# A change to a kernel

A Trainium2 kernel in raw Bass. Each change is traced through the code before it is run; then its result is given, and at the end why.

## The inputs

From the reference program:

~~~python
D_MODEL = 2048
BATCH = 1
SEQ = 256
DEPTH = 1
PLE_DIM = 256
EPS = 1e-6
GM_CHUNK = 128
GM_GROUP_DIM = 128
GM_GROUPS = D_MODEL // 256
GM_WIDTH = GM_GROUPS * GM_GROUP_DIM
DN_HEAD_DIM = 128
DN_HEADS = D_MODEL // DN_HEAD_DIM
DN_WIDTH = DN_HEADS * DN_HEAD_DIM
DN_CONV = 4
DN_CHUNK = 64
D_FF = ((-(-(8 * D_MODEL) // 3) + 255) // 256) * 256
IN_SIZES = (2 * GM_WIDTH, 3 * DN_WIDTH, DN_WIDTH, DN_HEADS, DN_HEADS, 2 * D_MODEL)
IN_WIDTH = sum(IN_SIZES)
IN_SPLIT_POINTS = tuple(int(c) for c in np.cumsum(IN_SIZES)[:-1])
kernel_name = "hybrid_gmlp_gated_deltanet_block"
~~~

The reference program's inputs, by name, type and shape:

~~~text
x: float32 [1, 256, 2048]
p: float32 [1, 1, 256, 256]
norm_mix: float32 [1, 2048]
w_in: float32 [1, 2048, 14368]
gm_v_norm: float32 [1, 1024]
gm_w_s: float32 [1, 8, 128, 128]
gm_b_s: float32 [1, 8, 128]
dn_conv_w: float32 [1, 4, 6144]
dn_a_log: float32 [1, 16]
dn_dt_bias: float32 [1, 16]
dn_out_norm: float32 [1, 128]
w_branch_a: float32 [1, 1024, 2048]
w_branch_b: float32 [1, 2048, 2048]
w_out: float32 [1, 2048, 2048]
norm_ffn: float32 [1, 2048]
w_gate_up: float32 [1, 2048, 11264]
w_down: float32 [1, 5632, 2048]
ple_norm: float32 [1, 2048]
w_ple_gate: float32 [1, 2048, 2048]
w_ple_proj: float32 [1, 256, 2048]
norm_final: float32 [2048]
~~~

## The kernel

This version passes the check below. Parts that the changes do not touch are left out, as marked.

~~~python
import itertools
import numpy as np
import concourse.bass as bass
from concourse import mybir
F32 = mybir.dt.float32
F32R = mybir.dt.float32r
ACT = mybir.ActivationFunctionType
ALU = mybir.AluOpType
ds = bass.ds
P = 128
SEQ = 256
D = 2048
TILES = SEQ // P
KD = D // P
HEADS = 16
GROUP = 4
NGROUPS = HEADS // GROUP
# ... lines 18 to 24 left out
HALF_K = 4
WIDE_K = 2
RING = 4
# ... lines 28 to 42 left out
PLAN = [("v", 1, 2 * HWIDE, (1, 1)), ("qkvz", NGROUPS, GH, (4, 4)), ("u", 1, 4 * HID, (2, 2)),
        ("mix", NB // 2, 2 * MIX, (4, 4)), ("out", 2, 4 * HID, (2, 2)), ("ffn", FB // 2, 4 * HID, (2, 2)),
# ... lines 45 to 54 left out
for _name, _n, _low in (("qkvz", 8 * NGROUPS, 7 * NGROUPS), ("u", 4, 4), ("mix", 4 * NB, 4 * NB), ("ffn", 2 * FB, 2 * FB)):
# ... lines 56 to 62 left out
def build(nc, win, wba, wa, wb, wo, wgu, wd, wpg, wpp, xT_d, pT_d, cols_d, hv_d, gmw_d, gmb_d, fin_d, out_d):
    scratch_m = nc.dram_tensor("inv_in", (8, 4, 32, 32), F32, kind="Internal").ap()
    scratch_g = nc.dram_tensor("gate_rows", (HEADS, SEQ), F32, kind="Internal").ap()
# ... lines 66 to 73 left out
    def sem(name):
        return nc.alloc_semaphore(name)
# ... lines 76 to 78 left out
    xT = at("xT", [P, KD, SEQ], F32)
    ax = at("ax", [P, KD, 2, SEQ], F32R)
    ahi, alo = ax[:, :, 0], ax[:, :, 1]
    region = cursor[0]
    cursor[0] += 2 * KF * SEQ * 4
    def shared(name, shape, dt, kib):
        return at(name, shape, dt, offset=region + int(kib * 1024))
# ... lines 86 to 92 stand in the diff
    qkT = shared("qkT", [P, 8, P], F32, 50)
    inv = shared("inv", [P, 8, P], F32, 54)
    invT = shared("invT", [P, 8, P], F32, 58)
# ... lines 96 to 99 left out
    blk_xT = shared("blk_xT", [P, 8, 32], F32, 69)
    diagT = shared("diagT", [P, 8, 32], F32, 70)
    diag = shared("diag", [P, 8, 32], F32, 73)
# ... lines 103 to 109 stand in the diff
    uT = shared("uT", [P, GMT, SEQ], F32, 28)
    gb = shared("gb", [P, GROUP, SEQ], F32, 28)
    gmw = shared("gmw", [P, GMT, P], F32, 24)
    gmb = shared("gmb", [P, GMT, P], F32, 36)
    ytmp = shared("ytmp", [P, GMT, SEQ], F32, 16)
    wba_sb = shared("wba_sb", [P, KD, 48], F32, 62)
    wsp = shared("wsp", [P, KD, 112], F32R, 74)
    g1 = shared("g1", [48, SEQ], F32, 71)
    g2 = shared("g2", [48, SEQ], F32, 72)
    mask_m = shared("mask_m", [P, P], F32, 85)
    mask_q = shared("mask_q", [P, P], F32, 85.5)
    bg = shared("bg", [80, SEQ], F32, 86)
    ident = shared("ident", [P, P], F32, 87)
    ya = shared("ya", [P, GMT, 2, SEQ], F32R, 72)
    yahi, yalo = ya[:, :, 0], ya[:, :, 1]
    yb = shared("yb", [P, KD, 2, SEQ], F32R, 40)
    ybhi, yblo = yb[:, :, 0], yb[:, :, 1]
    mx = shared("mx", [P, KD, 2, SEQ], F32R, 0)
    mhi, mlo = mx[:, :, 0], mx[:, :, 1]
    fx = shared("fx", [P, KF, 2, SEQ], F32R, 0)
# ... lines 130 to 136 left out
    R = at("R", [P, SEQ], F32)
    Rt = at("Rt", [P, SEQ], F32)
    hv = at("hv", [48, 3], F32)
    tok = at("tok", [P, 5, TILES, HEADS], F32)
    length = at("length", [P, 3, 8], F32)
    kr = at("kr", [P, 4, TILES, GROUP], F32)
# ... lines 143 to 150 left out
    sqsum = at("sqsum", [P, 2, SEQ], F32)
    t = [at(f"t{n}", [P, GROUP, SEQ], F32) for n in range(3)]
# ... lines 153 to 156 left out
    pre = at("pre", [P, GROUP, SEQ + 4], F32)
    px = at("px", [P, PLE // P, 2, SEQ], F32R, offset=pre_at)
    phi, plo = px[:, :, 0], px[:, :, 1]
    acc = [nc.alloc_psum_tensor(f"acc{n}", [P, 2, WIDE], F32) for n in range(2)]
# ... lines 161 to 166 left out
    psv = [heads(x, SEQ) for x in psf]
    psq = [heads(x, P) for x in psf]
    raw_in = [sem(f"raw_in{n}") for n in range(RING)]
    hi_done, lo_done, half_used = sem("hi_done"), sem("lo_done"), sem("half_used")
# ... lines 171 to 179 left out
    ba_dve, ba_act, tok_T, tok_done = sem("ba_dve"), sem("ba_act"), sem("tok_T"), sem("tok_done")
    tok_eg = sem("tok_eg")
    low_taken, part_summed, pw_low = sem("low_taken"), sem("part_summed"), sem("pw_low")
# ... lines 183 to 190 stand in the diff
    m_stored, m_in, x_inv, x_stored, invT_placed, inv_zero = (sem("m_stored"), sem("m_in"), sem("x_inv"), sem("x_stored"),
                                                           sem("invT_placed"), sem("inv_zero"))
    exp_done, q_turned, q_summed = sem("exp_done"), sem("q_turned"), sem("q_summed")
    merge_out, merge_act, merge_dve = sem("merge_out"), sem("merge_act"), sem("merge_dve")
    delta_out, delta_act, delta_dve = sem("delta_out"), sem("delta_act"), sem("delta_dve")
    o_mean, o_root, o_turned, ps_free = sem("o_mean"), sem("o_root"), sem("o_turned"), sem("ps_free")
    o_squared, o_scaled, diagT_in, eye_made, diag_turned = sem("o_squared"), sem("o_scaled"), sem("diagT_in"), sem("eye_made"), sem("diag_turned")
# ... lines 198 to 215 left out
    def load_half(sp, src, row, h, n):
        if not (isinstance(h, int) and h < RING):
            sp.wait_ge(lo_done, h - RING + 1)
        sp.dma_start(raw[:, n % RING], src[ds(row, P), :].rearrange("p (k n) -> p k n", k=HALF_K)).then_inc(raw_in[n % RING], 16)
    def split_hi(act, phase, i, n):
        h, s = half_of(phase, i, n + LEAD), (n + LEAD) % RING
        if isinstance(h, int) and h >= TOTAL:
            return
        act.wait_ge(raw_in[s], i * (16 * PER[phase] // RING) + 16 * (H0[phase] // RING + (n + LEAD) // RING + 1))
        if not (isinstance(h, int) and h < RING):
            act.wait_ge(half_used, h - RING + 1)
        nc.scalar.activation(whi[:, s], raw[:, s], ACT.Copy).then_inc(hi_done, 1)
    def split_lo(dve, phase, i, n):
        h, s = half_of(phase, i, n + LEAD), (n + LEAD) % RING
        if isinstance(h, int) and h >= TOTAL:
# ... lines 231 to 241 left out
    def use_half(pe, phase, i, n, buf, first, last, h, x, rows=False, into=acc, low_first=False):
        s = n % RING
        if rows:
# ... lines 245 to 251 left out
            for kt in range(WIDE_K):
                for m in range(TILES):
                    mm = nc.tensor.matmul(into[buf][:, m], x[:, WIDE_K * h + kt, 0, m * P:(m + 1) * P], wlo_w[:, s, kt],
                                          start=False, stop=last and kt == WIDE_K - 1, skip_group_check=True)
        else:
            def high(begin, end):
                pe.wait_ge(hi_done, half_of(phase, i, n) + 1)
                for kt in range(HALF_K):
                    for m in range(2):
                        mm = times_high(acc[buf][:, m], s, kt, m, x, HALF_K * h + kt, begin and kt == 0, end and kt == HALF_K - 1)
                return mm
            def low(begin, end):
                pe.wait_ge(lo_done, half_of(phase, i, n) + 1)
                for kt in range(HALF_K):
                    for m in range(2):
                        mm = times_low(acc[buf][:, m], s, kt, m, x, HALF_K * h + kt, begin and kt == 0, end and kt == HALF_K - 1)
                return mm
            if low_first:
                low(first, False)
                mm = high(False, last)
            else:
                high(first, False)
                mm = low(False, last)
        mm.then_inc(half_used, 1)
    def use_pair(pe, phase, i, n, buf, first, last, h, x, low_first):
        def high(begin, end):
            for p in range(2):
                pe.wait_ge(hi_done, half_of(phase, i, n + p) + 1)
                for kt in range(HALF_K):
                    for m in range(2):
                        mm = times_high(acc[buf][:, m], (n + p) % RING, kt, m, x, HALF_K * (h + p) + kt,
                                        begin and p == 0 and kt == 0, end and p == 1 and kt == HALF_K - 1)
                if low_first:
                    mm.then_inc(half_used, 1)
        def low(begin, end):
            for p in range(2):
                pe.wait_ge(lo_done, half_of(phase, i, n + p) + 1)
                for kt in range(HALF_K):
                    for m in range(2):
                        mm = times_low(acc[buf][:, m], (n + p) % RING, kt, m, x, HALF_K * (h + p) + kt,
                                       begin and p == 0 and kt == 0, end and p == 1 and kt == HALF_K - 1)
                if not low_first:
                    mm.then_inc(half_used, 1)
# ... lines 295 to 317 left out
    def carry_wait(eng):
        eng.sem_inc(waits_carried, 1)
    def bc(ap, n):
        return ap.unsqueeze(2).to_broadcast([ap.shape[0], ap.shape[1], n])
# ... lines 322 to 328 left out
    with nc.Block() as block:
# ... lines 330 to 381 left out
        def _(pool):
# ... lines 383 to 401 left out
            g.memset(invT[:], 0.0).then_inc(inv_zero, 1)
# ... lines 403 to 407 left out
            for q in range(8):
                pool.wait_ge(x0_sq, q + 1)
                g.tensor_tensor(sqsum[:], sqsum[:], piece(t[1], q % 2), ALU.add).then_inc(sq_added, 1)
                pool.wait_ge(sq_added, q + 1)
            INV_STEPS = 63
            def invert(d, v):
                chain(g.tensor_copy(blk_x[:], blk_eye[:]), v + 1)
                pool.wait_ge(m_in, 64 * (d + 1))
                for j in range(31):
# ... lines 417 to 420 left out
                    chain(g.tensor_tensor(blk_x[:, j + 1:32, 0:c], blk_x[:, j + 1:32, 0:c], tmp, ALU.add), v + 3 + 2 * j)
                carry_wait(pool)
                g.tensor_copy(blk_xT[:], blk_x[:].rearrange("p i c -> p c i")).then_inc(x_inv, 1)
                pool.wait_ge(diagT_in, 16 * (d + 1))
                carry_wait(pool)
                for a in range(4):
                    g.tensor_copy(invT[32 * a:32 * a + 32, :, 32 * a:32 * a + 32], diagT[32 * a:32 * a + 32]).then_inc(invT_placed, 1)
                    pool.wait_ge(invT_placed, 4 * d + a + 1)
                    carry_wait(pool)
# ... lines 430 to 448 stand in the diff
            pool.dma_start(gmb[:].rearrange("p g n -> p (g n)"), gmb_d.to_broadcast([P, GM])).then_inc(gm_bias_in, 16)
            pool.wait_ge(gm_in, 16)
# ... lines 451 to 454 left out
            def residual(n):
# ... lines 456 to 459 left out
                with pool.Fori(0, 2) as i:
                    for q in range(4):
                        pool.wait_ge(s["sq"], 4 * i + q + 1)
                        g.tensor_tensor(sqsum[:], sqsum[:], piece(t[1], q % 2), ALU.add).then_inc(s["added"], 1)
# ... lines 464 to 487 left out
        def _(pe):
            mm = nc.tensor.matmul
            def gemm(phase, i, n0, halves, buf, use, x, rows=False, after=None, h0=0):
                acc_free(pe, phase, i, buf, use)
                for n in range(halves):
                    use_half(pe, phase, i, n0 + n, buf, n == 0, n == halves - 1, h0 + n, x, rows)
                    if after and n in after:
                        after[n]()
# ... lines 496 to 535 left out
            def turn_k(g):
                pe.wait_ge(conv_silu, 2 * g + 1)
# ... lines 538 to 540 left out
                last.then_inc(k_turned, 1)
            def turn_q(g):
                pe.wait_ge(conv_silu, 2 * g + 2)
                pe.wait_ge(ps_free, g + 1)
                for x in range(8):
                    last = nc.tensor.transpose(psq[0][:, x], tok_tile(conv[0], x // 2, x % 2), ident[:])
                last.then_inc(q_turned, 1)
            def gram_m(g):
# ... lines 549 to 552 left out
                pe.wait_ge(conv_silu, 2 * g + 1)
# ... lines 554 to 557 left out
            def gram_q(g):
                pe.wait_ge(conv_silu, 2 * g + 2)
                pe.wait_ge(negm_done, g + 1)
                for m in range(TILES):
                    for h in range(GROUP):
                        last = mm(psq[1][:, 4 * m + h], tok_tile(conv[1], h, m), tok_tile(conv[0], h, m), start=True, stop=True)
                last.then_inc(gram_q_out, 1)
            def transpose_v(d):
                pe.wait_ge(convv_silu, d + 1)
                pe.wait_ge(qkT_done, d + 1)
                for m in range(TILES):
                    for h in range(GROUP):
                        last = nc.tensor.transpose(psq[1][:, 4 * m + h], tok_tile(conv[2], h, m), ident[:])
                last.then_inc(vT_out, 1)
            PAIRS = ((0, 32), (64, 96))
            def merge32_a(d):
                pe.wait_ge(diagT_in, 16 * (d + 1))
                pe.wait_ge(q_meaned, d + 1)
                carry_wait(pe)
                for a, (top, low) in enumerate(PAIRS):
                    for x in range(8):
                        last = mm(ps[0][top:top + 32, a, 32 * x:32 * x + 32], negm[low:low + 32, x, top:top + 32],
                                  diagT[low:low + 32, x], start=True, stop=True)
                last.then_inc(merge_out, 1)
            def merge32_b(d):
# ... lines 583 to 585 left out
                carry_wait(pe)
                for a, (top, low) in enumerate(PAIRS):
                    for x in range(8):
                        last = mm(ps[1][top:top + 32, a, 32 * x:32 * x + 32], diag[top:top + 32, x],
                                  p32[top:top + 32, x], start=True, stop=True)
                for x in range(8):
                    last = mm(ps[1][32:64, 0, 256 + 32 * x:288 + 32 * x], p32[0:32, x], diag[0:32, x], start=True, stop=True)
                last.then_inc(merge_out, 1)
            def merge64_a(d):
# ... lines 595 to 597 left out
                carry_wait(pe)
                for x in range(8):
                    last = mm(ps[0][0:64, 0, 64 * x:64 * x + 64], negm[64:128, x, 0:64], invT[64:128, x, 64:128], start=True, stop=True)
                last.then_inc(merge_out, 1)
            def merge64_b(d):
                pe.wait_ge(merge_dve, 4 * d + 3)
                carry_wait(pe)
                for x in range(8):
                    last = mm(ps[0][0:64, 1, 64 * x:64 * x + 64], inv[0:64, x, 0:64], p64[:, x], start=True, stop=True)
                last.then_inc(merge_out, 1)
            def first_tile(d):
                pe.wait_ge(merge_dve, 4 * d + 4)
# ... lines 610 to 628 stand in the diff
                pe.wait_ge(qdec_done, d + 1)
                for h in range(GROUP):
                    mm(psq[1][:, 2 * h], qkT[:, h], vnew[:, h], start=True, stop=True)
                    mm(psq[1][:, 2 * h + 1], qkT[:, 4 + h], vnew[:, 4 + h], start=True, stop=False)
                    last = mm(psq[1][:, 2 * h + 1], qdec[:, h], state[:, h], start=False, stop=True)
                last.then_inc(delta_out, 1)
# ... lines 635 to 648 stand in the diff
                def put(n, f, *a):
                    if n0 <= n < n0 + width:
                        steps.setdefault(n - n0, []).append(lambda: f(*a))
# ... lines 652 to 654 left out
                if d is not None:
                    for n, f in FINISH.items():
                        put(n, f, d)
                if g is not None:
                    for n, f in (FIRST if isinstance(g, int) else START).items():
                        put(n, f, g)
                return steps
            def group(g, d):
                for p in range(8):
                    after = {n: (lambda fs: lambda: [f() for f in fs])(fs) for n, fs in stages(d, g, p * HID, HID).items()}
                    if p < 6:
                        gemm("qkvz", g, p * HID, HID, p % 2, p // 2, ax, after=after)
                    else:
                        gemm("qkvz", g, p * HID, HID, p % 2, p // 2, ax, rows=True, after=after, h0=(p - 6) * HID)
            gemm("v", 0, 0, HWIDE, 0, 0, ax, rows=True,
                 after={0: x_part(1), 1: x_part(2), 3: x_part(3), 5: x_part(4)})
            gemm("v", 0, HWIDE, HWIDE, 1, 0, ax, rows=True, after={1: first_sum, 3: r_columns, 4: beta_a})
            group(0, None)
            with pe.Fori(1, NGROUPS) as g:
                group(g, g - 1)
            def spatial():
                pe.wait_ge(v_normed, TILES)
                pe.wait_ge(gm_masked, 1)
                pe.wait_ge(delta_act, 3 * NGROUPS)
                for x in (4, 5, 6, 7, 0, 1, 2, 3):
                    if x == 0:
                        pe.wait_ge(ps_free, NGROUPS + 1)
                    for m in range(TILES):
                        last = mm(psv[x // 4][:, x % 4, m * P:(m + 1) * P], vg[:, m, x * P:(x + 1) * P], gmw[:, x], start=True, stop=True)
                last.then_inc(sv_out, 1)
            def last_steps(n0, width):
                return {n: (lambda fs: lambda: [f() for f in fs])(fs) for n, fs in stages(NGROUPS - 1, None, n0, width).items()}
            for p in range(4):
                gemm("u", 0, p * HID, HID, p % 2, p // 2, ax, after=last_steps(p * HID, HID))
            def operand_ready(done, last):
                return lambda: pe.wait_ge(done, last)
            def mix(i, after=None):
                for b in range(2):
                    if after and b == 0:
                        gemm("mix", i, MIX * b, HID, 0, 2 * b, ax, after=after)
                    else:
                        gemm_pairs("mix", i, MIX * b, HID, 0, 2 * b, ax)
                    gemm_pairs("mix", i, MIX * b + HID, HID, 1, 2 * b, ax)
                    if after and b == 0:
                        pe.wait_ge(ya_lo, 1)
                        gemm("mix", i, 2 * HID, HGM, 0, 1, ya, after={0: operand_ready(ya_lo, 2)})
                        pe.wait_ge(yb_lo, 1)
                        gemm("mix", i, 2 * HID + HGM, HID, 1, 1, yb, after={h: operand_ready(yb_lo, h + 2) for h in range(HID - 1)})
# ... lines 703 to 709 stand in the diff
            for b in range(4):
                gemm("out", 0, b * HID, HID, b % 2, b // 2, mx, after={2: operand_ready(mix_lo, 8)} if b == 0 else None)
            with pe.Fori(1, 2) as i:
# ... lines 713 to 717 left out
            def ple_sum():
# ... lines 719 to 721 left out
                for m in range(TILES):
                    for k in range(2):
                        last = mm(psf[0][:, m:m + 1], sqsum[:, k, m * P:(m + 1) * P], ones[:, 0:1], start=(k == 0), stop=(k == 1))
                last.then_inc(sq_summed, 1)
            def turn_x(part):
# ... lines 727 to 732 left out
                for m in range(TILES):
                    for k in range(8):
                        last = nc.tensor.transpose(psq[m][:, k], xT[:, 8 * part + k, m * P:(m + 1) * P], eye[:])
                last.then_inc(x_turned, 1)
            def narrow(n, k0, buf, m, begin, end):
                s = n % RING
                for kt in range(HALF_K):
# ... lines 740 to 742 left out
                    mm(o, xh, whi[:, s, kt], start=begin and kt == 0, stop=False, skip_group_check=True)
                    mm(o, xh, wlo[:, s, kt], start=False, stop=False, skip_group_check=True)
                    last = mm(o, xl, whi[:, s, kt], start=False, stop=end and kt == HALF_K - 1, skip_group_check=True)
# ... lines 746 to 748 left out
            for b in range(4):
                gemm("ffn", 0, b * HID, HID, b % 2, b // 2, ax, after=first.get(b))
# ... lines 751 to 788 left out
        def _(act):
# ... lines 790 to 803 left out
            def z_part(g):
                acc_full(act, "qkvz", g, 7 * HID)
                if not (isinstance(g, int) and g == 0):
                    act.wait_ge(o_scaled, g)
                    carry_wait(act)
# ... lines 809 to 814 left out
            def silu_z(g):
                act.wait_ge(part_summed, 8 * g + 8)
                carry_wait(act)
                for m in range(TILES):
                    f(zt[:, m], zt[:, m], ACT.Silu, scale=rcol[:, m:m + 1]).then_inc(z_silu, 1)
            def norm_o(d):
                act.wait_ge(o_turned, d + 1)
                f(oT[:, ds(GROUP * d, GROUP)], psv[0], ACT.Copy, scale=cols[:, C_DNO:C_DNO + 1]).then_inc(ps_free, 1)
# ... lines 823 to 837 left out
            def silu_qk(c, p, g):
                act.wait_ge(conv_done, 12 * g + 4 * (p + 1))
                f(conv[c][:], conv[c][:], ACT.Silu).then_inc(conv_silu, 1)
            def silu_k(g):
                silu_qk(1, 0, g)
            def square_k(g):
                act.wait_ge(k_turned, g + 1)
# ... lines 845 to 848 left out
            def silu_q(g):
                silu_qk(0, 1, g)
            def k_root(d):
                act.wait_ge(k_summed, 5 * d + 3)
                f(kr[:, 3], kr[:, 0], ACT.Sqrt).then_inc(k_rooted, 1)
            def g_exp(d):
                rows_in(act, d)
                f(vnew[:, 4:8], gb[:, :, P:SEQ], ACT.Exp).then_inc(exp_done, 1)
            def g_store(g):
                act.wait_ge(ba_dve, 7)
                carry_wait(act)
                act.dma_start(scratch_g, bg[32:48, :]).then_inc(g_stored, 16)
            def g_load(g):
                act.wait_ge(g_stored, 16)
                carry_wait(act)
                load_rows(act, 0, g_first_in)
            def decay_m(d):
                act.wait_ge(diff_done, 2 * d + 1)
                f(negm[:], negm[:], ACT.Exp, scale=-1.0).then_inc(decay_done, 1)
            def decay_q(d):
                act.wait_ge(diff_done, 2 * d + 2)
                f(qkT[:], qkT[:], ACT.Exp).then_inc(decay_done, 1)
            def silu_v(d):
                act.wait_ge(conv_done, 12 * d + 12)
                f(conv[2][:], conv[2][:], ACT.Silu).then_inc(convv_silu, 1)
            def copy_p32(d):
# ... lines 875 to 881 left out
            def copy_inv(d):
                act.wait_ge(merge_out, 4 * d + 2)
                f(inv[32:64, :, 0:32], heads(ps[1][32:64, 0, 256:512], 32), ACT.Copy).then_inc(merge_act, 1)
            def copy_v0(d):
                act.wait_ge(delta_out, 5 * d + 1)
                f(vnew[:, 0:4], psq[1][:, 0:4], ACT.Copy).then_inc(delta_act, 1)
            def copy_v1(d):
                act.wait_ge(delta_out, 5 * d + 4)
                f(vnew[:, 4:8], psq[0][:, 4:8], ACT.Copy).then_inc(delta_act, 1)
            def copy_o(d):
                act.wait_ge(delta_out, 5 * d + 5)
                f(t[2][:], psv[1], ACT.Copy).then_inc(delta_act, 1)
            def o_rt(d):
                act.wait_ge(o_mean, 3 * d + 3)
                f(length[:, 2], length[:, 2], ACT.Sqrt).then_inc(o_root, 1)
            def store_m(g):
                act.wait_ge(negm_done, g + 1)
                carry_wait(act)
# ... lines 900 to 902 left out
            def load_m(g):
                act.wait_ge(m_stored, 64 * (g + 1))
                carry_wait(act)
# ... lines 906 to 908 left out
            def store_x(d):
                act.wait_ge(x_inv, d + 1)
                carry_wait(act)
                for q in range(4):
                    act.dma_start(scratch_x[:, :, :, q].rearrange("x a c i -> (x a) c i"),
                                  blk_xT[32 * q:32 * q + 32]).then_inc(x_stored, 16)
            def load_diag(d):
# ... lines 916 to 924 stand in the diff
                f(wsp[:, :, 0:48], wba_sb[:], ACT.Copy).then_inc(wba_split, 1)
            def ba_part():
                act.wait_ge(ba_out, 1)
                f(g2[:], ps[1][64:112, 0, 0:SEQ], ACT.Copy).then_inc(ba_out, 1)
# ... lines 929 to 939 left out
            def tok_exp():
                act.wait_ge(tok_done, 2)
                f(tok[:, 3], tok[:, 1], ACT.Exp).then_inc(tok_eg, 1)
# ... lines 943 to 973 left out
            for n in range(GH):
# ... lines 975 to 990 left out
                for stage in START.get(n, ()):
                    stage(0)
            with act.Fori(1, NGROUPS) as g:
                for n in range(GH):
# ... lines 995 to 997 left out
                    for stage in START.get(n, ()) if n < 5 else ():
                        stage(g)
                    for stage in FINISH.get(n, ()):
                        stage(g - 1)
                    for stage in START.get(n, ()) if n >= 5 else ():
# ... lines 1003 to 1006 left out
            def yb_high(d):
                act.wait_ge(delta_out, 5 * NGROUPS)
                if d == NGROUPS - 1:
                    act.wait_ge(ps_free, NGROUPS + 1)
                f(ybhi[:, 4 * d:4 * d + 4], oT[:, 4 * d:4 * d + 4], ACT.Copy).then_inc(yb_hi, 1)
# ... lines 1012 to 1017 stand in the diff
                f(yahi[:, 4 * j:4 * j + 4], ytmp[:, 4 * j:4 * j + 4], ACT.Copy).then_inc(ya_hi, 1)
            for n in range(PER["u"]):
                if n == 0:
                    block_part(7, NGROUPS - 1)
# ... lines 1022 to 1024 left out
                for stage in FINISH.get(n, ()):
                    stage(NGROUPS - 1)
                if n in (4, 8, 12):
                    u_block(n // 4 - 1)
                if n == 14:
                    yb_high(0)
# ... lines 1031 to 1037 stand in the diff
                    for n in range(a, b):
                        split_hi(act, "mix", i, n)
                        for stage in extra.get(n, ()):
                            stage()
                for b in range(2):
                    for j in range(2):
                        split_mix(MIX * b + j * HID, MIX * b + (j + 1) * HID)
                        low_part("mix", i, MIX * b + (j + 1) * HID, j, piece(t[j], b))
                        act.wait_ge(gate_scaled, 4 * i + 2 * b + j + 1)
                        f(piece(t[j], b), piece(t[j], b), ACT.Sigmoid).then_inc(gate_sig, 1)
                    n = MIX * b + 2 * HID + HGM
                    split_mix(n - HGM, n)
                    low_part("mix", i, n, 0, piece(t[2], b))
                    split_mix(n, n + HID)
                    act.wait_ge(mix_prod, 6 * i + 3 * b + 1)
                    low_part("mix", i, n + HID, 1, piece(t[0], b))
                    act.wait_ge(mix_prod, 6 * i + 3 * b + 3)
                    f(tiles(mhi, 2 * i + b), piece(t[2], b), ACT.Copy).then_inc(mix_hi, 1)
            u_part(3)
            u_block(3)
            mix(0, YS)
            with act.Fori(1, NB // 2) as i:
                mix(i)
# ... lines 1061 to 1140 left out
        def _(dve):
# ... lines 1142 to 1145 left out
            def mean(n):
                dve.wait_ge(sq_summed, n + 1)
                v.tensor_scalar(Rt[:], psf[0][:, 0:SEQ], 1.0 / D, EPS, ALU.mult, ALU.add).then_inc(mean_inv, 1)
# ... lines 1149 to 1161 left out
            def sum_parts(phase, n, buf, dst):
                dve.wait_ge(low_taken, L0[phase] + n + 1)
                v.tensor_tensor(dst, accv[buf][:, :, 0], dst, ALU.add).then_inc(part_summed, 1)
                dve.wait_ge(part_summed, E0[phase] + n + 1)
                dve.sem_inc(acc_read[buf], 1)
            def evac(p, g):
# ... lines 1168 to 1172 left out
                elif p == 7:
                    acc_full(dve, "qkvz", g, 8 * HID)
                    v.tensor_tensor(zt, acc[buf][:], zt, ALU.add).then_inc(part_summed, 1)
                else:
                    dst = piece(pre, buf)[:, :, 4:]
                    dve.wait_ge(low_taken, 7 * g + p + 1)
                    v.tensor_tensor(dst, accv[buf][:, :, 0], dst, ALU.add).then_inc(part_summed, 1)
                dve.wait_ge(part_summed, 8 * g + p + 1)
                dve.sem_inc(acc_read[buf], 1)
                if p < 6:
# ... lines 1183 to 1188 stand in the diff
                        y = conv[c][:, h]
                        w = cols[:, ds(C_CONV + tap * 48 + c * HEADS + GROUP * g + h, 1)]
                        src = pre[:, h, 1 + tap:1 + tap + SEQ]
                        if tap == 0:
                            ins = v.tensor_scalar(y, src, w, None, ALU.mult)
                        else:
                            dve.wait_ge(conv_mac, 36 * g + 12 * p + 6 * pair + 2 * (tap - 1) + n + 1)
                            ins = v.scalar_tensor_tensor(y, src, w, y, ALU.mult, ALU.add)
# ... lines 1197 to 1201 left out
            def k_scale(g):
                dve.wait_ge(qk_sq, 2 * g + 1)
                x = kr[:, 0].rearrange("p m h -> p (m h)")
                v.tensor_reduce(x, t[1][:].rearrange("p h (m n) -> p (h m) n", n=P), mybir.AxisListType.X, ALU.add).then_inc(k_summed, 1)
                dve.wait_ge(k_summed, 5 * g + 1)
                v.tensor_scalar(x, x, EPS, None, ALU.add).then_inc(k_summed, 1)
                dve.wait_ge(k_summed, 5 * g + 2)
                v.reciprocal(x, x).then_inc(k_summed, 1)
# ... lines 1210 to 1218 stand in the diff
                v.tensor_reduce(x, t[0][:].rearrange("p h (m n) -> p (h m) n", n=P), mybir.AxisListType.X, ALU.add).then_inc(q_summed, 1)
                dve.wait_ge(q_summed, g + 1)
                v.tensor_scalar(x, x, EPS, P * EPS, ALU.add, ALU.mult).then_inc(q_meaned, 1)
            def decay_q(g):
                dve.wait_ge(conv_silu, 2 * g + 2)
                dve.wait_ge(exp_done, g + 1)
                v.tensor_tensor(qdec[:], conv[0][:, :, P:SEQ], vnew[:, 4:8, :], ALU.mult).then_inc(qdec_done, 1)
            def token(k, m, h, d):
                return tok[:, k, m, ds(GROUP * d + h, 1)]
            def tokens(k, m, d):
                return bc(tok[:, k, m, ds(GROUP * d, GROUP)], P)
            def diff_m(d):
                rows_in(dve, d)
                for m in range(TILES):
                    for h in range(GROUP):
# ... lines 1234 to 1236 left out
            def diff_q(d):
                for m in range(TILES):
                    for h in range(GROUP):
# ... lines 1240 to 1242 left out
            def make_negm(d):
                dve.wait_ge(gram_m_out, d + 1)
                dve.wait_ge(decay_done, 2 * d + 1)
                for m in range(TILES):
                    for h in range(GROUP):
                        x = v.scalar_tensor_tensor(negm[:, 4 * m + h], psq[1][:, 4 * m + h], kr[:, 1, m, h:h + 1], negm[:, 4 * m + h],
                                                   ALU.mult, ALU.mult)
                x.then_inc(negm_done, 1)
            def scale_v(d):
                dve.wait_ge(k_rooted, d + 1)
                v.tensor_tensor(kr[:, 3], kr[:, 3], tok[:, 0, :, ds(GROUP * d, GROUP)], ALU.mult).then_inc(v_weighed, 1)
                dve.wait_ge(vT_out, d + 1)
                dve.wait_ge(v_weighed, d + 1)
                for m in range(TILES):
                    v.tensor_tensor(vbeta[:, 4 * m:4 * m + 4], psq[1][:, 4 * m:4 * m + 4], bc(kr[:, 3, m], P), ALU.mult).then_inc(v_scaled, 1)
            def make_qkT(d):
                dve.wait_ge(gram_q_out, d + 1)
                dve.wait_ge(decay_done, 2 * d + 2)
                v.tensor_tensor(qkT[:], psq[1], qkT[:], ALU.mult).then_inc(qkT_done, 1)
# ... lines 1262 to 1264 left out
            def copy_invT32(d):
                dve.wait_ge(merge_out, 4 * d + 2)
                for a, (top, low) in enumerate(((0, 32), (64, 96))):
                    v.tensor_copy(invT[top:top + 32, :, low:low + 32], heads(ps[1][top:top + 32, a, 0:256], 32)).then_inc(merge_dve, 1)
            def copy_p64(d):
                dve.wait_ge(merge_out, 4 * d + 3)
                v.tensor_copy(p64[:], heads(ps[0][0:64, 0], 64)).then_inc(merge_dve, 1)
# ... lines 1272 to 1283 stand in the diff
                dve.wait_ge(o_mean, 3 * d + 1)
                v.scalar_tensor_tensor(length[:, 2], length[:, 2], 1.0 / P, length[:, 0], ALU.mult, ALU.add).then_inc(o_mean, 1)
                dve.wait_ge(o_mean, 3 * d + 2)
                v.reciprocal(length[:, 2], length[:, 2]).then_inc(o_mean, 1)
            def o_scale(d):
                dve.wait_ge(o_root, d + 1)
                dve.wait_ge(z_silu, 2 * d + 2)
                for h in range(GROUP):
                    for m in range(TILES):
                        o = t[2][:, h, m * P:(m + 1) * P]
                        x = v.scalar_tensor_tensor(o, o, length[:, 2, 2 * h + m:2 * h + m + 1], zt[:, m, h * P:(h + 1) * P],
# ... lines 1295 to 1302 stand in the diff
                if g is not None:
                    for stage in START.get(n, ()):
                        stage(g)
                if d is not None:
                    for stage in FINISH.get(n, ()):
# ... lines 1308 to 1310 left out
            def beta_a():
                dve.wait_ge(ba_out, 2)
                for q in range(2):
                    v.tensor_tensor(g1[:], ps[1][0:48, 0, q * SEQ:(q + 1) * SEQ], g1[:] if q else g2[:], ALU.add).then_inc(ba_out, 1)
# ... lines 1315 to 1317 left out
                v.tensor_scalar(g1[32:48, :], g1[32:48, :], hv[32:48, 0:1], None, ALU.add).then_inc(ba_dve, 1)
# ... lines 1319 to 1326 left out
            def sum_g():
                dve.wait_ge(ba_act, 4)
                v.scalar_tensor_tensor(g1[32:48, :], g1[32:48, :], 0.0, g2[32:48, :], ALU.max, ALU.add).then_inc(ba_dve, 1)
# ... lines 1330 to 1332 left out
                for m in range(TILES):
                    v.tensor_tensor_scan(bg[32:48, m * P:(m + 1) * P], ones[32:48, :], g2[32:48, m * P:(m + 1) * P], 0.0,
                                         ALU.mult, ALU.add).then_inc(ba_dve, 1)
            def tok_copy():
                dve.wait_ge(tok_T, 1)
                src = psf[1][:, 0:160].rearrange("p (m c) -> p m c", m=TILES)
                for k in (1, 0, 2):
                    v.tensor_copy(tok[:, k], src[:, :, 32 * k:32 * k + 16]).then_inc(tok_done, 1)
                dve.wait_ge(tok_done, 3)
                v.tensor_scalar(tok[:, 4], tok[:, 0], -1.0, None, ALU.mult).then_inc(tok_done, 1)
                dve.wait_ge(tok_eg, 1)
                v.tensor_tensor(tok[:, 3], tok[:, 3], tok[:, 0], ALU.mult).then_inc(tok_done, 1)
                dve.wait_ge(tok_done, 5)
                dve.sem_inc(ps_free, 1)
            def v_norm():
                dve.wait_ge(v_gelu, 8)
                v.tensor_tensor(vrms[:], vsum[:, 0], vsum[:, 1], ALU.add).then_inc(v_mean, 1)
                dve.wait_ge(v_mean, 1)
                v.tensor_scalar(vrms[:], vrms[:], 1.0 / GM, EPS, ALU.mult, ALU.add).then_inc(v_mean, 1)
# ... lines 1352 to 1382 left out
            with dve.Fori(1, NGROUPS) as g:
# ... lines 1384 to 1390 left out
            def yb_low(d):
                dve.wait_ge(yb_hi, d + 1)
                v.tensor_tensor(yblo[:, 4 * d:4 * d + 4], oT[:, 4 * d:4 * d + 4], ybhi[:, 4 * d:4 * d + 4].bitcast(F32),
                                ALU.subtract).then_inc(yb_lo, 1)
            def sv_bias():
                dve.wait_ge(sv_out, 1)
                dve.wait_ge(gm_bias_in, 16)
                for x in range(GMT):
                    ins = v.scalar_tensor_tensor(ytmp[:, x].rearrange("p (m t) -> p m t", m=TILES),
                                                 psv[x // 4][:, x % 4].rearrange("p (m t) -> p m t", m=TILES), cols[:, C_GMV + x:C_GMV + x + 1],
                                                 over(gmb[:, x], TILES), ALU.mult, ALU.add)
# ... lines 1402 to 1411 left out
                dve.wait_ge(ya_hi, j + 1)
                v.tensor_tensor(yalo[:, 4 * j:4 * j + 4], ytmp[:, 4 * j:4 * j + 4], yahi[:, 4 * j:4 * j + 4].bitcast(F32), ALU.subtract).then_inc(ya_lo, 1)
            for n in range(PER["u"]):
# ... lines 1415 to 1421 stand in the diff
                if n == 10:
# ... lines 1423 to 1429 stand in the diff
                dve.wait_ge(done, blk + 1)
                v.tensor_tensor(tiles(lo, blk), src, tiles(hi, blk).bitcast(F32), ALU.subtract).then_inc(signal, 1)
            def mix(i, extra={}):
                def split_mix(a, b):
                    for n in range(a, b):
                        split_lo(dve, "mix", i, n)
                        for stage in extra.get(n, ()):
                            stage()
                for b in range(2):
                    n, blk = MIX * b, 2 * i + b
                    for j in range(2):
                        split_mix(n + j * HID, n + (j + 1) * HID)
                        times_row("mix", 4 * blk + j, j, piece(t[j], b), gate_scaled)
                    split_mix(n + 2 * HID, n + 2 * HID + HGM)
                    sum_parts("mix", 4 * blk + 2, 0, piece(t[2], b))
                    dve.wait_ge(gate_sig, 2 * blk + 1)
                    v.tensor_tensor(piece(t[2], b), piece(t[2], b), piece(t[0], b), ALU.mult).then_inc(mix_prod, 1)
                    split_mix(n + 2 * HID + HGM, n + MIX)
                    sum_parts("mix", 4 * blk + 3, 1, piece(t[0], b))
                    dve.wait_ge(gate_sig, 2 * blk + 2)
                    v.tensor_tensor(piece(t[1], b), piece(t[0], b), piece(t[1], b), ALU.mult).then_inc(mix_prod, 1)
                    dve.wait_ge(mix_prod, 3 * blk + 2)
                    v.tensor_tensor(piece(t[2], b), piece(t[2], b), piece(t[1], b), ALU.add).then_inc(mix_prod, 1)
                    take_lo(mhi, mlo, piece(t[2], b), blk, mix_hi, mix_lo)
            mix(0, YS)
            with dve.Fori(1, NB // 2) as i:
                mix(i)
            def residual(n, phase, halves, gain):
                s = res[n]
                with dve.Fori(0, 2) as i:
                    for b in range(4):
# ... lines 1461 to 1464 left out
                        v.tensor_tensor(x, part[:, :, 0], x, ALU.add).then_inc(s["xh"], 1)
                        dve.wait_ge(s["xh"], q + 1)
                        v.tensor_tensor(x, part[:, :, 1], x, ALU.add).then_inc(s["x"], 1)
                        dve.wait_ge(s["x"], q + 1)
                        dve.sem_inc(acc_read[b % 2], 1)
                        v.tensor_tensor(piece(t[0], b % 2), x, bc(cols[:, ds(gain + 2 * q, 2)], SEQ), ALU.mult).then_inc(s["gain"], 1)
# ... lines 1471 to 1500 left out
            def ple_mean():
                dve.wait_ge(sq_summed, 3)
                v.tensor_scalar(xmean[:], psf[0][:, 0:TILES], 1.0 / D, EPS, ALU.mult, ALU.add).then_inc(mean_inv, 1)
                dve.wait_ge(mean_inv, 5)
                v.reciprocal(xmean[:], xmean[:]).then_inc(mean_inv, 1)
            def ple_add(u, m):
# ... lines 1507 to 1512 left out
                v.tensor_tensor(x, x, y, ALU.add).then_inc(ple_x, 1)
# ... lines 1514 to 1521 left out
            for u in range(3):
                v.tensor_tensor(xpart[:], xpart[:] if u else xsum[:, :, 0], xsum[:, :, u + 1], ALU.add).then_inc(fin_part, 1)
                dve.wait_ge(fin_part, u + 1)
            v.tensor_scalar(xpart[:], xpart[:], 1.0 / D, EPS, ALU.mult, ALU.add).then_inc(fin_part, 1)
            dve.wait_ge(fin_part, 4)
            for m in range(TILES):
                ple_add(4, m)
                dve.wait_ge(ple_sq, 2 * len(UNITS) - 2 + m + 1)
                v.scalar_tensor_tensor(xmean[:, m:m + 1], xsum[:, m, 4:5], 1.0 / D, xpart[:, m:m + 1], ALU.mult, ALU.add).then_inc(fin_inv, 1)
# ... lines 1531 to 1582 left out
~~~

## The check

Each version is built for the chip and then run in the instruction-level simulator with its race detector on. The run must end, and the outputs must be finite and agree with the reference within bounds. A version can fail by a data race, a semaphore race, a deadlock, NaN or inf, wrong values, a read of memory that it has not written, or a refusal by the build. The simulator fills memory that was never written with NaN and refuses most reads of bytes that still belong to an earlier tile.

## Change 1, to the kernel above

~~~diff
--- before.py
+++ after.py
@@ -86,7 +86,7 @@
     oT = shared("oT", [P, HEADS, SEQ], F32, 0)
     conv = [shared(f"conv_{c}", [P, GROUP, SEQ], F32, 16 + 4 * n) for n, c in enumerate("qkv")]
     vbeta = shared("vbeta", [P, 8, P], F32, 36)
-    kbeg = shared("kbeg", [P, GROUP, P], F32, 40)
+    kend = shared("kend", [P, GROUP, P], F32, 34)
     ktail = shared("ktail", [P, GROUP, P], F32, 42)
     qdec = shared("qdec", [P, GROUP, P], F32, 44)
     negm = shared("negm", [P, 8, P], F32, 46)
@@ -103,7 +103,6 @@
     vnew = shared("vnew", [P, 8, P], F32, 74)
     p32 = shared("p32", [P, 8, 32], F32, 78)
     p64 = shared("p64", [64, 8, 64], F32, 79)
-    nwT = shared("nwT", [P, GROUP, P], F32, 81)
     state = shared("state", [P, GROUP, P], F32, 83)
     vg = xT[:].rearrange("p k n -> p (k n)")[:, 0:TILES * GM].rearrange("p (m n) -> p m n", m=TILES)
     zt = xT[:].rearrange("p k n -> p (k n)")[:, TILES * GM:TILES * (GM + WIDE)].rearrange("p (m n) -> p m n", m=TILES)
@@ -183,8 +182,8 @@
     pre_done, conv_mac, conv_done, conv_silu = sem("pre_done"), sem("conv_mac"), sem("conv_done"), sem("conv_silu")
     convv_silu = sem("convv_silu")
     qk_sq, g_stored, g_first_in, g_in = sem("qk_sq"), sem("g_stored"), sem("g_first_in"), sem("g_in")
-    q_meaned, k_turned, k_summed, k_rooted, v_weighed = (sem("q_meaned"), sem("k_turned"), sem("k_summed"), sem("k_rooted"),
-                                                         sem("v_weighed"))
+    q_meaned, k_turned, k_summed, k_rooted, v_weighed, k_kept = (sem("q_meaned"), sem("k_turned"), sem("k_summed"), sem("k_rooted"),
+                                                                 sem("v_weighed"), sem("k_kept"))
     diff_done, decay_done, qdec_done = sem("diff_done"), sem("decay_done"), sem("qdec_done")
     gram_m_out, gram_q_out, negm_done, qkT_done = sem("gram_m_out"), sem("gram_q_out"), sem("negm_done"), sem("qkT_done")
     vT_out, k_scaled, v_scaled = sem("vT_out"), sem("k_scaled"), sem("v_scaled")
@@ -430,19 +429,26 @@
             def square_o(d):
                 pool.wait_ge(delta_act, 3 * d + 3)
                 g.tensor_tensor(t[0][:], t[2][:], t[2][:], ALU.mult).then_inc(o_squared, 1)
+            def keep_k(n):
+                pool.wait_ge(conv_silu, n)
+                carry_wait(pool)
+                g.tensor_copy(kend[:], conv[1][:, :, P:SEQ]).then_inc(k_kept, 1)
+            keep_k(1)
             v0 = 4
             with pool.Fori(0, NGROUPS - 1) as d:
                 invert(d, v0 + d * INV_STEPS)
                 pool.wait_ge(exp_done, d + 1)
                 pool.wait_ge(diff_done, 2 * d + 2)
                 load_rows(pool, d + 1, g_in)
+                pool.wait_ge(delta_out, 5 * d + 3)
+                keep_k(2 * d + 3)
                 square_o(d)
             v0 += (NGROUPS - 1) * INV_STEPS
             invert(NGROUPS - 1, v0)
             v0 += INV_STEPS
             pool.wait_ge(vT_out, NGROUPS)
             pool.dma_start(gmw[:], gmw_d).then_inc(gm_in, 16)
-            pool.wait_ge(k_scaled, 2 * NGROUPS)
+            pool.wait_ge(k_scaled, NGROUPS)
             pool.dma_start(praw, pT_d).then_inc(p_in, 16)
             square_o(NGROUPS - 1)
             pool.wait_ge(delta_out, 5 * NGROUPS - 1)
@@ -610,19 +616,21 @@
                 for h in range(GROUP):
                     last = mm(psq[1][:, h], invT[:, h], vbeta[:, h], start=True, stop=True)
                 last.then_inc(delta_out, 1)
-                for h in range(GROUP):
-                    last = mm(psq[1][:, 4 + h], kbeg[:, h], invT[:, 4 + h], start=True, stop=True)
-                last.then_inc(delta_out, 1)
             def carry(d):
                 pe.wait_ge(delta_act, 3 * d + 1)
                 for h in range(GROUP):
                     last = mm(psq[0][:, h], ktail[:, h], vnew[:, h], start=True, stop=True)
                 last.then_inc(delta_out, 1)
+            def keys_state(d):
+                pe.wait_ge(k_kept, d + 1)
+                pe.wait_ge(delta_dve, 2 * d + 1)
+                for h in range(GROUP):
+                    last = mm(psq[1][:, 4 + h], kend[:, h], state[:, h], start=True, stop=True)
+                last.then_inc(delta_out, 1)
             def second_tile(d):
                 pe.wait_ge(delta_dve, 2 * d + 2)
                 for h in range(GROUP):
-                    mm(psq[0][:, 4 + h], invT[:, 4 + h], vbeta[:, 4 + h], start=True, stop=False)
-                    last = mm(psq[0][:, 4 + h], nwT[:, h], state[:, h], start=False, stop=True)
+                    last = mm(psq[0][:, 4 + h], invT[:, 4 + h], vbeta[:, 4 + h], start=True, stop=True)
                 last.then_inc(delta_out, 1)
             def outputs(d):
                 pe.wait_ge(delta_act, 3 * d + 2)
@@ -635,14 +643,14 @@
             def turn_o(d):
                 pe.wait_ge(o_scaled, d + 1)
                 if not isinstance(d, int):
-                    pe.wait_ge(k_scaled, 2 * d + 4)
+                    pe.wait_ge(k_scaled, d + 2)
                 for x in range(8):
                     last = nc.tensor.transpose(psq[0][:, x], t[2][:, x // 2, x % 2 * P:(x % 2 + 1) * P], ident[:])
                 last.then_inc(o_turned, 1)
             FINISH = {5: merge32_a, 6: merge32_b, 7: merge64_a, 8: merge64_b, 9: first_tile, 10: carry,
-                      11: second_tile, 12: outputs, 22: turn_o}
+                      11: keys_state, 12: second_tile, 13: outputs, 22: turn_o}
             EARLY = {22: gram_q}
-            START = {12: turn_k, 14: gram_m, 28: lambda g: (turn_q(g), transpose_v(g))}
+            START = {13: turn_k, 15: gram_m, 28: lambda g: (turn_q(g), transpose_v(g))}
             FIRST = {5: tok_columns, 12: lambda g: (turn_k(g), gram_m(g)), 28: START[28]}
             def stages(d, g, n0, width):
                 steps = {}
@@ -703,7 +711,7 @@
                     else:
                         gemm_pairs("mix", i, MIX * b + 2 * HID, HGM, 0, 2 * b + 1, ya)
                         gemm_pairs("mix", i, MIX * b + 2 * HID + HGM, HID, 1, 2 * b + 1, yb)
-            mix(0, after={0: lambda: turn_o(NGROUPS - 1), 2: spatial})
+            mix(0, after={1: lambda: turn_o(NGROUPS - 1), 2: spatial})
             with pe.Fori(1, NB // 2) as i:
                 mix(i)
             pe.wait_ge(mix_lo, 6)
@@ -916,9 +924,9 @@
                 act.wait_ge(x_stored, 64 * (d + 1))
                 carry_wait(act)
                 act.dma_start(diagT[:], scratch_x.rearrange("x a c q i -> (a c q) x i")).then_inc(diagT_in, 16)
-            FINISH = {1: (silu_z,), 2: (store_x,), 3: (load_diag,), 6: (copy_p32,), 7: (copy_inv,), 10: (copy_v0,), 12: (copy_v1,),
-                      13: (copy_o,), 15: (o_rt,), 23: (norm_o,)}
-            START = {10: (silu_k,), 11: (decay_m,), 13: (square_k,), 15: (k_root,), 16: (store_m,), 17: (load_m,), 18: (silu_q,),
+            FINISH = {1: (silu_z,), 2: (store_x,), 3: (load_diag,), 6: (copy_p32,), 7: (copy_inv,), 10: (copy_v0,), 13: (copy_v1,),
+                      14: (copy_o,), 16: (o_rt,), 23: (norm_o,)}
+            START = {10: (silu_k,), 11: (decay_m,), 14: (square_k,), 16: (k_root,), 17: (store_m,), 18: (load_m, silu_q),
                      20: (g_exp, decay_q), 25: (silu_v,), 29: (square_q,)}
             def wba_hi():
                 act.wait_ge(ba_in, 32)
@@ -1012,6 +1020,8 @@
             def u_part(b):
                 act.wait_ge(q_meaned, NGROUPS)
                 act.wait_ge(gram_q_out, NGROUPS)
+                if b == 3:
+                    act.wait_ge(o_mean, 3 * NGROUPS - 2)
                 low_part("u", 0, (b + 1) * HID, b % 2, piece(t[0], b % 2))
             def ya_high(j):
                 act.wait_ge(ya_dve, j + 1)
@@ -1031,7 +1041,7 @@
                 if n == 9:
                     act.wait_ge(p_in, 16)
                     f(phi, praw, ACT.Copy).then_inc(p_hi, 1)
-            YS = {0: (lambda: yb_high(1),), 1: (lambda: norm_o(NGROUPS - 1), lambda: yb_high(2)), 5: (lambda: ya_high(0),),
+            YS = {0: (lambda: o_rt(NGROUPS - 1), lambda: yb_high(1)), 1: (lambda: yb_high(2),), 2: (lambda: norm_o(NGROUPS - 1),), 5: (lambda: ya_high(0),),
                   6: (lambda: ya_high(1),), 7: (lambda: yb_high(3),)}
             def mix(i, extra={}):
                 def split_mix(a, b):
@@ -1183,6 +1193,8 @@
                     v.tensor_tensor(dst, dst, over(R[:], 2), ALU.mult).then_inc(pre_done, 1)
             def convolve(c, p, g, pair):
                 dve.wait_ge(pre_done, 6 * g + 2 * p + pair + 1)
+                if c == 1 and not (isinstance(g, int) and g == 0):
+                    dve.wait_ge(k_kept, g)
                 for tap in range(4):
                     for n in range(2):
                         h = 2 * pair + n
@@ -1210,9 +1222,8 @@
                 v.tensor_tensor(ktail[:], psq[0][:, 0:4], tokens(2, 0, g), ALU.mult).then_inc(k_scaled, 1)
                 dve.wait_ge(k_summed, 5 * g + 3)
                 v.tensor_tensor(kr[:, 1], kr[:, 0], tok[:, 4, :, ds(GROUP * g, GROUP)], ALU.mult).then_inc(k_summed, 1)
-                v.tensor_tensor(kr[:, 2, 1], kr[:, 0, 1], tok[:, 3, 1, ds(GROUP * g, GROUP)], ALU.mult).then_inc(k_summed, 1)
+                v.scalar_tensor_tensor(kr[:, 2, 1], kr[:, 0, 1], -1.0, tok[:, 3, 1, ds(GROUP * g, GROUP)], ALU.mult, ALU.mult).then_inc(k_summed, 1)
                 dve.wait_ge(k_summed, 5 * g + 5)
-                v.tensor_tensor(kbeg[:], psq[0][:, 4:8], bc(kr[:, 2, 1], P), ALU.mult).then_inc(k_scaled, 1)
             def q_mean(g):
                 dve.wait_ge(qk_sq, 2 * g + 2)
                 x = length[:, 0]
@@ -1272,12 +1283,14 @@
             def copy_invT64(d):
                 dve.wait_ge(merge_out, 4 * d + 4)
                 v.tensor_copy(invT[0:64, :, 64:128], heads(ps[0][0:64, 1], 64)).then_inc(merge_dve, 1)
-            def copy_nwT(d):
+            def copy_state(d):
                 dve.wait_ge(delta_out, 5 * d + 2)
-                v.tensor_scalar(nwT[:], psq[1][:, 4:8], -1.0, None, ALU.mult).then_inc(delta_dve, 1)
-            def copy_state(d):
+                v.tensor_copy(state[:], psq[0][:, 0:4]).then_inc(delta_dve, 1)
+            def less_state(d):
                 dve.wait_ge(delta_out, 5 * d + 3)
-                v.tensor_copy(state[:], psq[0][:, 0:4]).then_inc(delta_dve, 1)
+                for h in range(GROUP):
+                    x = v.scalar_tensor_tensor(vbeta[:, 4 + h], psq[1][:, 4 + h], kr[:, 2, 1, h:h + 1], vbeta[:, 4 + h], ALU.mult, ALU.add)
+                x.then_inc(delta_dve, 1)
             def o_inv(d):
                 dve.wait_ge(o_squared, d + 1)
                 v.tensor_reduce(length[:, 2], t[0][:].rearrange("p h (m n) -> p (h m) n", n=P), mybir.AxisListType.X, ALU.add).then_inc(o_mean, 1)
@@ -1295,8 +1308,8 @@
                                                    ALU.mult, ALU.mult)
                 x.then_inc(o_scaled, 1)
             FINISH = {5: (turn_diag,), 7: (copy_invT32,), 8: (copy_p64,),
-                      9: (copy_invT64,), 10: (copy_nwT,), 11: (copy_state,), 14: (o_inv,), 18: (o_scale,)}
-            START = {10: (diff_m,), 14: (k_scale,), 15: (make_negm,), 17: (diff_q,), 22: (decay_q,), 24: (make_qkT,), 29: (scale_v,),
+                      9: (copy_invT64,), 11: (copy_state,), 12: (less_state,), 15: (o_inv,), 18: (o_scale,)}
+            START = {10: (diff_m,), 15: (k_scale,), 16: (make_negm,), 17: (diff_q,), 22: (decay_q,), 24: (make_qkT,), 29: (scale_v,),
                      30: (q_mean,)}
             CONV = {5: conv_a(1, 0), 9: conv_b(1, 0), 14: conv_a(0, 1), 16: conv_b(0, 1), 21: conv_a(2, 2), 24: conv_b(2, 2)}
             def steps(n, d, g):
@@ -1415,7 +1428,6 @@
                 split_lo(dve, "u", 0, n)
                 steps(n, NGROUPS - 1, None)
                 if n == 15:
-                    o_scale(NGROUPS - 1)
                     yb_low(0)
                 if n in (3, 7, 11):
                     u_block(n // 4)
@@ -1423,7 +1435,7 @@
                     dve.wait_ge(p_hi, 1)
                     v.tensor_tensor(plo, praw, phi.bitcast(F32), ALU.subtract).then_inc(p_lo, 1)
             u_block(3)
-            YS = {0: (lambda: yb_low(1),), 3: (sv_bias,),
+            YS = {0: (lambda: yb_low(1), lambda: o_scale(NGROUPS - 1)), 3: (sv_bias,),
                   4: (lambda: ya_mult(0), lambda: ya_mult(1)), 5: (lambda: ya_low(0),), 6: (lambda: ya_low(1),),
                   7: (lambda: yb_low(2),), 8: (lambda: yb_low(3),)}
             def take_lo(hi, lo, src, blk, done, signal):
~~~

### Trace

1. Diff inventory.
- Buffers: `kbeg` (40) and `nwT` (81) go. `kend`, [P,4,128] F32, 2 KiB, sits at 34..36.
- Semaphore `k_kept` is added.
- Pool: `keep_k(1)` before the loop and `keep_k(2*d+3)` inside it. The `k_scaled` wait drops to NGROUPS.
- PE: the second half of `first_tile` goes, `keys_state` is new (psq[1] 4:8), and `second_tile` has one matmul per head. `turn_o` waits `k_scaled` d+2. The slots move, and the last `turn_o` is at mix 1.
- ACT: slots shift, `u_part(3)` waits on `o_mean`, and YS gains `o_rt` while `norm_o` moves to 2.
- DVE: `convolve` waits `k_kept`, the sign moves into `kr[:, 2, 1]`, `copy_nwT` goes, and `less_state` is new. `o_scale(3)` moves to mix 0.

2. Does `kend` overlap anything live? `gb` is 28..32, `vbeta` 36..40, and `conv` 16..28. `uT` is [P,8,256], 28..36, so `uT[:, 6:8]` covers `kend`. The printed names suggest two tiles per u block, so block 3 would land there. DVE runs `u_block(3)` after the u loop, and `less_state(3)` at n=12 waited `delta_out` 18, the increment of `keys_state(3)`, the last reader of `kend`. ACT's use of block 3 comes after `u_part(3)`, which waits `o_mean` 10, a later DVE result. Both are ordered. Aliases in lines 96-99 and 130-136 are not visible.

3. Is the right key tile kept? `silu_k(g)` brings `conv_silu` to 2g+1. `keep_k(1)` waits 1 (g=0). The loop trips d=0,1,2 wait 3,5,7 (g=1,2,3). `k_kept` reaches 1,2,3,4, and `keys_state(d)` waits d+1, at most 4. Overwriting `kend` waits `delta_out` 5d+3, which is `keys_state(d)`. Overwriting `conv[1]` in group g waits `k_kept` g, the copy of group g-1. For g=0 there is no earlier copy. The last overwrite of `conv[1]` bytes is `ytmp` (16..24), by `sv_bias` on DVE after `less_state(3)`, and PE had waited `k_kept` 4 by then.

4. Can Pool deadlock? Trip d runs `invert(d)`, rows, wait 5d+3, keep, square. Trip 1 ends in group 2. `keep_k(5)` needs `silu_k(2)` (ACT slot 10), which needs the k convolution of group 2 (DVE slots 5 and 9), which needs `k_kept` 2, given in trip 0. `delta_out` 8 is `keys_state(1)` at PE slot 11, which needs `k_kept` 2, also given. `square_o(1)` needs `copy_o` at ACT 14, and `o_inv` at DVE 15 waits for that square. No cycle appears. The chain counts v0 are untouched, because `keep_k` increments only `k_kept`.

5. The `delta_out` order is `first_tile` 1, `carry` 2, `keys_state` 3, `second_tile` 4, `outputs` 5. Consumers: `copy_v0` 5d+1, `copy_state` 5d+2, `less_state` 5d+3, `copy_v1` 5d+4, `copy_o` 5d+5. `delta_dve` is 2d+1 for `copy_state` and 2d+2 for `less_state`, and the PE waits match. Pool's wait for 19 before the `gmb` load over `vbeta` still means `second_tile(3)` has read it.

6. Can PE hooks stall against the ring? `use_half` increments `half_used` before its hook runs. With RING 4, a split at slot 12 needs at most earlier halves if LEAD is 3 (LEAD is left out). Hook 11 waits DVE slot 11, hook 12 waits DVE slot 12, and hook 13 waits ACT slot 13. Each reaches its slot without the hook.

7. PSUM banks. `keys_state` writes psq[1] 4:8 (upper bank of ps[1]). Its earlier reader `copy_invT32` is on DVE before `copy_state`, whose increment PE waits for. `copy_v0` reads the lower bank only. `second_tile` writes psq[0] 4:8 after `less_state`, while `copy_state` has finished with 0:4. `outputs` rewrites both banks of psq[1] after `delta_act` 3d+2 (both ACT copies) and after `second_tile` waited for `less_state`. `turn_k` at 13 comes after `outputs` in `stages`, so psq[0] 4:8 has been read by `copy_v1`. `gram_m` at 15 follows `copy_o` at 14. Its own waits (549-552) are left out and unchanged.

8. Is the algebra the same? Before: second tile = inv·vbeta − (inv·kbeg)·state, with kbeg = K scaled by kr[2,1]. Now: inv·(vbeta − kr·(K·state)). `kend` is [feature, head, token], so `kend[:, h]` as stationary with `state[:, h]` gives [token, value], the layout of `vbeta[:, 4+h]`. `kr[:, 2, 1, h:h+1]` is per token and carries −1.0. Without `start=False`, `second_tile` needs no second term. `ktail` and `state` keep their scaling. The values agree.

9. Does `less_state(d)` see the right scalar? `k_scale(g)` writes kr in slot 15 of group g. `less_state(g)` runs in slot 12 of the next group, ahead of `k_scale(g+1)` at 15. The Trainium skill's Vector page warns that a same-engine scalar read needs a semaphore, and `dve.wait_ge(k_summed, 5 * g + 5)` remains after the write. `vbeta` was written by `scale_v` on DVE. The chain `copy_invT64` → `merge_dve` → PE → `delta_out` lies between. The operands are one PSUM tensor plus one SBUF tensor, fp32, all starting at partition 0. That keeps to the one-PSUM-input rule.

10. `k_scaled` now rises once per group, at `ktail`. `turn_o(d)` overwrites psq[0] holding group d+1's turned keys, so d+2 increments is right. `ktail` follows the wait for `qk_sq`, so ACT's square is covered too. Pool waits 4, the final total. Any `k_scaled` wait in a left-out line would be stale, but none is printed. For g=0, `turn_q` at 28 follows `gram_q`, which waits `negm_done`, later than `k_scale` on DVE.

11. Tail of the last group. The u loop has 16 slots. FINISH entries up to 15 run, so `o_inv(3)` runs, while ACT 16 (`o_rt`), DVE 18, PE 22 and ACT 23 must be called by hand. All four are: `o_rt` and `o_scale` at mix 0, `turn_o` at PE mix 1, `norm_o` at 2. ACT: `o_rt` waits `o_mean` 12 from DVE n=15, then `yb_high(1)`. DVE: `yb_low(1)`, then `o_scale`. PE hook 1 then passes, `norm_o` gives `ps_free` 5, and `spatial` at hook 2 waits for exactly that. ACT's split 2 needs only halves PE finished before hook 1. No cycle.

12. `t[0]` hazard: `square_o(3)` fills t[0] and `o_inv(3)` reads it. `u_part(3)` writes piece 1, guarded by `o_mean` ≥ 10, the count 3·3+1 of the reduce. The DVE use of `u_block(2)` (n=11) precedes `less_state` (12), which feeds the chain to `copy_o` and Pool. `t[2]` is rewritten by ACT only after `norm_o` waited `o_turned`.

13. Does anything overwrite the last inputs of `turn_o`? `ident` at 87 lies under `ya`, written after `sv_out`, which PE raises after `turn_o`. `yb_high(0)` at n=14 covers 40..48 after `delta_out` 20, when `ktail`, `qdec` and `negm` have been read. The later `o_scale` reads `zt` in xT. A reload of that region is not printed.

14. Weighing. No printed line yields a fault. The riskiest new access is the copy of `conv[1]` into `kend` across groups, closed by `dve.wait_ge(k_kept, g)` and `pool.wait_ge(delta_out, 5 * d + 3)`. What remains is left-out waits on `k_scaled` and unseen aliases of 34..36. The forecast is a pass.

Verdict before the run: it passes the check (chance of passing: 86 in 100).

### Result

The version passed the check. It also gave the right result on a Trainium2 chip.

## Why change 1 passed

A near version failed with a data race:

~~~text
RaceCondition: Single-core race (core 0)
WRITE(t0_115) without proper synchronization with prior op READ(t0_115) which is DVE instruction #679, but this WRITE is only synchronized with DVE instructions through #675.
Prior Instruction I-12668 : DVE TensorReduce wait:S[o_squared]>=4 out=[dt.float32@length_104_set+16:[[24, 128], [1, 8]]] in=[dt.float32@t0_115_set:[[1024, 128], [128, 8], [1, 128]]] op=AluOpType.add axis=AxisListType.X  update:S[o_mean]++1
[cut]
~~~

From that version to this one:

~~~diff
--- before.py
+++ after.py
@@ -1021,4 +1021,6 @@
                 act.wait_ge(q_meaned, NGROUPS)
                 act.wait_ge(gram_q_out, NGROUPS)
+                if b == 3:
+                    act.wait_ge(o_mean, 3 * NGROUPS - 2)
                 low_part("u", 0, (b + 1) * HID, b % 2, piece(t[0], b % 2))
             def ya_high(j):
~~~

The weak place is `t[0]` at the end of the u phase. `square_o(3)` fills it, `o_inv(3)` reduces it on DVE, and `u_part(3)` on ACT then writes `piece(t[0], 1)`. In the kernel before the change ACT reached `o_rt(3)` in slot 15, inside the 16-slot u loop. Its `act.wait_ge(o_mean, 3 * d + 3)` (12) stood before `u_part(3)` and protected the reduce. The change moves `o_rt` to slot 16, outside that loop, and calls it in mix 0, after `u_part(3)`.

The added `act.wait_ge(o_mean, 3 * NGROUPS - 2)` restores the order. Each group raises `o_mean` three times, so groups 0 to 2 give 9, and the reduce of group 3, which comes first, makes 10.

The near version lacks only this wait and its `if b == 3:`. Its message names a WRITE of `t0_115` not ordered after DVE #679. The prior op is a TensorReduce waiting for `o_squared` 4, with its output in `length`, which is `o_inv(3)`. The differing lines make `u_part(3)` the likely writer; the cut message does not name it. The deciding rule, that a read must be ordered before another engine's overwrite, is backed by the message. The Trainium skill's overview also says that engines run independently, ordered only by semaphores. This version also gave the right result on the chip.

The trace in hindsight. The forecast was right. Step 12 decided it: `u_part(3)` is "guarded by `o_mean` ≥ 10", the exact access of the near race, though it omits that the moved `o_rt` had been the old guard. Step 14 ranked the `conv[1]` copy as riskiest; the near run points to `t[0]` instead.

Step 3 is false: "The last overwrite of `conv[1]` bytes is `ytmp` (16..24)". `mx` starts at 0 and spans 32 KiB, so it also covers 20..24 later, and so does `fx`. Its conclusion stands, since these come later still.

Step 4 says that "`keep_k` increments only `k_kept`". That is false as written: `keep_k` also calls `carry_wait(pool)`, which increments `waits_carried`. No printed line waits on that semaphore, and the run shows that the chain counts still hold.

Step 6 assumes LEAD is 3. Steps 2, 7, 10 and 13 lean on left-out lines (aliases, `gram_m` waits, `k_scaled` waits, a reload). The passing check settles those doubts for this input.

To carry over. When a change moves an instruction whose wait came before a later write on the same engine, check whether that wait also protected another engine's read of the buffer being rewritten, and recount the semaphore value that must replace it.
